# A change to a kernel

A Trainium2 kernel in raw Bass. Each change is traced through the code before it is run; then its result is given, and at the end why.

## The inputs

From the reference program:

~~~python
D_MODEL = 1024
BATCH = 1
SEQ = 2048
DEPTH = 1
EPS = 1e-6
HEAD_DIM = 64
GLA_HEADS = 4
GLA_DK = 48
GLA_DV = 96
GLA_WIDTH = GLA_HEADS * GLA_DV
GLA_GATE_RANK = 16
GLA_GATE_TEMP = 16.0
GLA_CHUNK = 64
LRU_WIDTH = 256
LRU_BLOCKS = 8
LRU_BLOCK = LRU_WIDTH // LRU_BLOCKS
LRU_C = 8.0
LRU_CONV = 4
SWA_HEADS = 6
SWA_WIDTH = SWA_HEADS * HEAD_DIM
DILATED_PATTERNS = ((128, 1), (512, 4), (2048, 16))
SWA_BLOCK = 128
ROPE_THETA = 500000.0
ROPE_DIM = HEAD_DIM // 4
MIX_WIDTH = GLA_WIDTH + LRU_WIDTH + SWA_WIDTH
FFN_DIM = 2816
FFN_CONV = 3
IN_SPLITS = (GLA_HEADS * GLA_DK, GLA_HEADS * GLA_DK, GLA_WIDTH, GLA_WIDTH, GLA_GATE_RANK,
             LRU_WIDTH, LRU_WIDTH, SWA_WIDTH, SWA_WIDTH, SWA_WIDTH)
IN_COLS = sum(IN_SPLITS)
kernel_name = 'hymba_style_gla_rglru_dilated_swa_trunk'
_drawn_inputs = setup_inputs
def setup_inputs(seed: int = 0) -> dict:
    key = jax.random.key(seed)
    ks = jax.random.split(key, 22)
    a0 = jax.random.uniform(ks[12], (DEPTH, LRU_WIDTH), jnp.float32, minval=0.9, maxval=0.999)
    a_base = a0 ** (1.0 / LRU_C)
    lru_lambda = jnp.log(a_base) - jnp.log1p(-a_base)
    return {
        'x': jax.random.normal(ks[0], (BATCH, SEQ, D_MODEL), jnp.float32),
        'norm_mix': _gain(ks[1], (DEPTH, D_MODEL)),
        'w_in': _normal(ks[2], (DEPTH, D_MODEL, IN_COLS), D_MODEL ** -0.5),
        'gla_w_gate': _normal(ks[3], (DEPTH, GLA_GATE_RANK, GLA_HEADS * GLA_DK), GLA_GATE_RANK ** -0.5),
        'gla_b_gate': _normal(ks[4], (DEPTH, GLA_HEADS * GLA_DK), 0.1),
        'gla_norm': _gain(ks[5], (DEPTH, GLA_DV)),
        'lru_conv_w': _normal(ks[6], (DEPTH, LRU_CONV, LRU_WIDTH), LRU_CONV ** -0.5),
        'lru_conv_b': _normal(ks[7], (DEPTH, LRU_WIDTH), 0.02),
        'lru_w_a': _normal(ks[8], (DEPTH, LRU_BLOCKS, LRU_BLOCK, LRU_BLOCK), LRU_BLOCK ** -0.5),
        'lru_b_a': _normal(ks[9], (DEPTH, LRU_WIDTH), 0.1),
        'lru_w_x': _normal(ks[10], (DEPTH, LRU_BLOCKS, LRU_BLOCK, LRU_BLOCK), LRU_BLOCK ** -0.5),
        'lru_b_x': _normal(ks[11], (DEPTH, LRU_WIDTH), 0.1),
        'lru_lambda': lru_lambda,
        'lru_norm': _gain(ks[13], (DEPTH, LRU_WIDTH)),
        'swa_norm': _gain(ks[14], (DEPTH, SWA_WIDTH)),
        'w_out': _normal(ks[15], (DEPTH, MIX_WIDTH, D_MODEL), MIX_WIDTH ** -0.5),
        'norm_ffn': _gain(ks[16], (DEPTH, D_MODEL)),
        'ffn_w_up': _normal(ks[17], (DEPTH, D_MODEL, 2 * FFN_DIM), D_MODEL ** -0.5),
        'ffn_conv_w': _normal(ks[18], (DEPTH, FFN_CONV, 2 * FFN_DIM), FFN_CONV ** -0.5),
        'ffn_conv_b': _normal(ks[19], (DEPTH, 2 * FFN_DIM), 0.02),
        'ffn_w_down': _normal(ks[20], (DEPTH, FFN_DIM, D_MODEL), FFN_DIM ** -0.5),
        'norm_final': _gain(ks[21], (D_MODEL,)),
    }
def setup_inputs(seed=0):
    import zlib
    import numpy as np
    out = dict(_drawn_inputs(seed))
    spreads = {}
    factors = {'gla_b_gate': 4.209, 'lru_b_a': 5.98, 'lru_b_x': 4.622, 'ffn_conv_b': 4.633}
    for name, (base, spread) in spreads.items():
        noise = np.random.default_rng([zlib.crc32(name.encode()), seed]).standard_normal(out[name].shape)
        drawn = base * np.exp(spread * noise) if base else spread * noise
        out[name] = __import__('jax').numpy.asarray(drawn.astype(out[name].dtype))
    for name, factor in factors.items():
        out[name] = (out[name] * factor).astype(out[name].dtype)
    return out
~~~

## The kernel

This version passes the check below. Parts that the changes do not touch are left out, as marked.

~~~python
from contextlib import ExitStack
import numpy as np
import concourse.bass as bass
from concourse import mybir
F32 = mybir.dt.float32
F32R = mybir.dt.float32r
BF16 = mybir.dt.bfloat16
ALU = mybir.AluOpType
ACT = mybir.ActivationFunctionType
AX = mybir.AxisListType
P = 128
D = 1024
KT = D // P
S = 2048
NB = 512
BLOCKS = S // NB
EPS = 1e-6
T_BI, T_BG, T_AQ, T_AK, T_AV, T_AR, T_CQ, T_CK, T_CV = 0, 2, 4, 6, 8, 11, 14, 17, 20
TILES = 23
GLR_ROW = 112
GH = 4
DK = 48
DV = 96
GP = GH // 2
CH = 128
CHUNKS = S // CH
RANK = 16
TEMP = 16.0
LIMIT = 80.0 * TEMP
AW = GH * DV
LW = 256
LT = LW // P
LTAPS = 4
C_TAP, C_BIAS, C_BA, C_BX, C_LAM, C_NORM = 0, 4, 5, 6, 7, 8
# ... lines 35 to 41 stand in the diff
    nc.clear_and_free_semaphores(used)
    nc.all_engine_barrier()
def product(pe, out, w_hi, w_lo, x_hi, x_lo, x_ready=None):
    n = len(w_hi)
    for k in range(n):
        if x_ready is not None:
            pe.wait_ge(x_ready[k % len(x_ready)], k // len(x_ready) + 1)
        pe.matmul(out, w_hi[k], x_hi[k], start=(k == 0), stop=False)
        pe.matmul(out, w_hi[k], x_lo[k], start=False, stop=False)
        last = pe.matmul(out, w_lo[k], x_hi[k], start=False, stop=(k == n - 1))
    return last
def mixer_front(nc, x_t, norm_gain, w_tiles, proj_t, gate_w, gate_b, chunk_starts, causal, ident, gla_gain, lr_consts, lr_gate_w, mix_t):
    with ExitStack() as ctx:
        used = []
        ctx.callback(free_semaphores, nc, used)
        def sb(name, shape, dt=F32):
            return ctx.enter_context(nc.sbuf_tensor(name, shape, dt))
        def sem(name):
            used.append(nc.alloc_semaphore(name))
            return used[-1]
        x_hi = sb("ip_x_hi", [P, KT, S], F32R)
        x_lo = sb("ip_x_lo", [P, KT, S], F32R)
        w_hi = sb("ip_w_hi", [P, 2, KT, P], F32R)
        w_lo = sb("ip_w_lo", [P, 2, KT, P], F32R)
        w_raw = sb("ip_w_raw", [P, KT, P])
        staged = sb("ip_staged", [P, 2, NB])
        rstd = sb("ip_rstd", [P, S])
        MAP = 62464
        sb("front_map", [P, MAP // 4])
        gain = sb("ip_gain", [P, KT])
        ones = sb("ip_ones", [P, P])
        eps = sb("ip_eps", [P, 1])
        def placed(name, shape, offset, dt=F32):
            return nc.alloc_sbuf_tensor_at(name, shape, dt, offset=FRONT_ORIGIN + offset)
        x_in = placed("ip_x_in", [P, 2, KT, NB], 0)
        squares = placed("ip_squares", [P, 3, NB], 32768)
        total = placed("ip_total", [P, 2, 2, NB], 38912)
        q_in = placed("gl_q_in", [P, 2, GP, CH], 0)
        k_in = placed("gl_k_in", [P, 2, GP, CH], 2048)
        v_in = placed("gl_v_in", [P, 2, 3, CH], 4096)
        low_rank = placed("gl_low_rank", [RANK, 2, CH], 7168)
        z = placed("gl_z", [P, GP, CH], 8192)
        z_abs = placed("gl_z_abs", [P, GP, CH], 9216)
        cum = placed("gl_cum", [P, GP, CH], 10240)
        to_mid = placed("gl_to_mid", [P, GP, CH], 11264)
        q_start = placed("gl_q_start", [P, 2, GP, CH], 12288)
        q_mid = placed("gl_q_mid", [P, 2, GP, CH], 14336)
        k_mid = placed("gl_k_mid", [P, 2, GP, CH], 16384)
        k_end = placed("gl_k_end", [P, 2, GP, CH], 18432)
        qk_border = placed("gl_qk_border", [P, 2, GP, CH], 20480)
        v_tok = placed("gl_v_tok", [P, AW], 22528)
        k_tok = placed("gl_k_tok", [P, GP, P], 24064)
        scores = placed("gl_scores", [P, GH, CH], 25088)
        state = placed("gl_state", [P, 2, GP, DV], 27136)
        w_gate = placed("gl_w_gate", [RANK, GP, P], 28672)
        starts = placed("gl_starts", [P, CH], 29696)
        keep = placed("gl_keep", [P, 2, CH], 30208, mybir.dt.uint32)
        idf = placed("gl_idf", [P, P], 31232)
        b_gate = placed("gl_b_gate", [P, GP], 31744)
        gl_gain = placed("gl_gain", [P, 3], 31776)
        e_end = placed("gl_e_end", [P, 2, GP], 31808)
        ss = placed("gl_ss", [P, 4, GH], 31840)
        gl_rstd = placed("gl_rstd", [P, 4, GH], 31904)
        lr_x = placed("lr_x", [P, LT, LTAPS - 1 + NB], 32768)
        root = placed("lr_root", [P, LT, NB], 32768)
        xc = placed("lr_xc", [P, LT, NB], 36896)
        r = placed("lr_r", [P, LT, NB], 40992)
        lr_rstd = placed("lr_rstd", [P, NB], 40992)
        i_x = placed("lr_i_x", [P, LT, NB], 45088)
        a2 = placed("lr_a2", [P, LT, NB], 49184)
        gate = placed("lr_gate", [P, LT, NB], 53280)
        lr_w = placed("lr_w", [P, LT, 2, P], 57376)
        c = placed("lr_c", [P, LT, C_NORM + 1], 59424)
        sp8 = placed("lr_sp8", [P, LT, 4], 59520)
# ... lines 116 to 183 left out
        exps_ready = sem("gl_exps_ready")
        end_saved = sem("gl_end_saved")
# ... lines 186 to 191 left out
        state_ready = sem("gl_state_ready")
# ... lines 193 to 233 left out
        def _(sp):
# ... lines 235 to 241 left out
                if b >= 2:
                    sp.wait_ge(x_ready, KT * (b - 1))
                    sp.wait_ge(square_ready, KT * (b - 1))
                if b == 0:
                    sp.dma_start(x_in[:, 0, 0:KT // 2, :], x_t[:, 0:KT // 2, blk(0)]).then_inc(x_first_loaded, 16)
                    sp.dma_start(x_in[:, 0, KT // 2:, :], x_t[:, KT // 2:, blk(0)]).then_inc(x_loaded[0], 16)
                else:
                    sp.dma_start(x_in[:, b % 2, :, :], x_t[:, :, blk(b)]).then_inc(x_loaded[b % 2], 16)
            def store(n):
                t, b = place(n)
                if is_gelu(n) or is_silu(n):
                    sp.wait_ge(curved, curves_up_to(n))
                else:
                    sp.wait_ge(bank_free, 8 + n + 1)
                sp.dma_start(proj_t[t][:, blk(b)], staged[:, n % 2, :]).then_inc(stored[n % 2], 16)
            def lr_load_consts():
                sp.wait_ge(sum_done, BLOCKS)
                sp.dma_start(c[:, :, :], lr_consts).then_inc(lr_consts_in, 16)
                sp.dma_start(lr_w[:, :, :, :], lr_gate_w).then_inc(lr_consts_in, 16)
            def lr_load_x(b):
                wait_landed(sp, 2 * b)
                wait_landed(sp, 2 * b + 1)
                if b:
                    sp.wait_ge(lr_h_ready, LT * b)
                    sp.dma_start(lr_x[:, :, :], proj_t[T_BI:T_BI + LT, :, b * NB - (LTAPS - 1):(b + 1) * NB].rearrange("g p s -> p g s")
                                 ).then_inc(lr_x_in, 16)
                else:
                    sp.wait_ge(lr_zeroed, 1)
                    sp.dma_start(lr_x[:, :, LTAPS - 1:], proj_t[T_BI:T_BI + LT, :, blk(0)].rearrange("g p s -> p g s")).then_inc(lr_x_in, 16)
            def lr_load_gate(b):
                wait_landed(sp, BLOCKS * (T_BG + LT - 1) + b)
                if b:
                    sp.wait_ge(lr_out_ready, LT * b)
                sp.dma_start(gate[:, :, :], proj_t[T_BG:T_BG + LT, :, blk(b)].rearrange("g p s -> p g s")).then_inc(lr_gate_in, 16)
            def lr_store(b):
                sp.wait_ge(lr_out_ready, LT * (b + 1))
                sp.dma_start(mix_t[3:5, :, blk(b)].rearrange("g p s -> p g s"), i_x[:, :, :]).then_inc(lr_stored, 16)
            def gl_load_consts():
                sp.wait_ge(x_ready, KT * BLOCKS)
                sp.wait_ge(sum_done, BLOCKS)
                for dst, src in ((w_gate[:, :, :], gate_w), (b_gate[:, :], gate_b), (starts[:, :], chunk_starts),
                                 (keep[:, :, :], causal), (idf[:, :], ident), (gl_gain[:, :], gla_gain)):
                    sp.dma_start(dst, src).then_inc(gl_consts_in, 16)
            def gl_load_low(j):
                at = slice(j * CH, (j + 1) * CH)
                wait_landed(sp, BLOCKS * T_AQ + j // 4)
                if j >= 2:
                    sp.wait_ge(z_ready, j - 1)
                sp.dma_start(low_rank[:, j % 2, :], proj_t[T_AQ, GLR_ROW:GLR_ROW + RANK, at]).then_inc(low_loaded[j % 2], 16)
            def gl_load_qkv(j):
                at = slice(j * CH, (j + 1) * CH)
                wait_landed(sp, BLOCKS * (T_AV + 2) + j // 4)
                if j >= 2:
                    sp.wait_ge(factors_ready, j - 1)
                    sp.wait_ge(turned, j - 1)
                for dst, t, tiles in ((q_in, T_AQ, GP), (k_in, T_AK, GP), (v_in, T_AV, 3)):
                    sp.dma_start(dst[:, j % 2, :, :], proj_t[t:t + tiles, :, at].rearrange("g p s -> p g s")).then_inc(qkv_loaded[j % 2], 16)
            def gl_load_r(j):
                at = slice(j * CH, (j + 1) * CH)
                wait_landed(sp, BLOCKS * (T_AR + 2) + j // 4)
                if j >= 2:
                    sp.wait_ge(gl_stored[j % 2], 16 * (j // 2))
                else:
                    sp.wait_ge(lr_stored, 16 * BLOCKS)
                sp.dma_start(r_in[:, j % 2, :, :], proj_t[T_AR:T_AR + 3, :, at].rearrange("g p s -> p g s")).then_inc(r_loaded[j % 2], 16)
            def gl_store(j):
                sp.wait_ge(out_ready, j + 1)
                sp.dma_start(mix_t[0:3, :, j * CH:(j + 1) * CH].rearrange("g p s -> p g s"), r_in[:, j % 2, :, :]).then_inc(gl_stored[j % 2], 16)
            load_weights(0)
            sp.dma_start(gain[:, :], norm_gain).then_inc(gain_in, 16)
            load_x(0)
            load_weights(1)
            load_x(1)
            load_x(2)
# ... lines 316 to 321 stand in the diff
                    lr_load_consts()
                if n == LR_AT[0] + 26:
                    gl_load_consts()
                for b in range(BLOCKS):
                    if n == LR_AT[b] - 3:
                        lr_load_x(b)
                    if n == LR_AT[b] + 2:
                        lr_load_gate(b)
                    if n == LR_AT[b] + 6:
                        lr_store(b)
# ... lines 332 to 341 stand in the diff
            for p in range(2):
                sp.wait_ge(stored[p], 16 + 16 * PROJECTS // 2)
            sp.wait_ge(lr_stored, 16 * BLOCKS)
            for p in range(2):
                sp.wait_ge(gl_stored[p], 16 * CHUNKS // 2)
        @block.gpsimd
        def _(pool):
            pool.wait_ge(gain_in, 16)
            def scale_weights(t):
                pool.wait_ge(w_loaded, 16 * (t + 1))
                pool.tensor_tensor(w_raw[:, :, :], w_raw[:, :, :], gain[:, :].unsqueeze(2).to_broadcast([P, KT, P]),
                                   ALU.mult).then_inc(w_scaled, 1)
            def gated_input(b):
                pool.wait_ge(lr_gates_ready, 2 * LT * (b + 1))
                pool.wait_ge(lr_conv, 3 * LT * (b + 1))
                pool.tensor_tensor(i_x[:, :, :], i_x[:, :, :], xc[:, :, :], ALU.mult).then_inc(lr_ix_ready, 1)
            def square_outputs(j):
                pool.wait_ge(o_ready, j + 1)
                if j:
                    pool.wait_ge(ss_ready, j)
                at = o_all[:, j % 4, :]
                pool.tensor_tensor(square[:, :], at, at, ALU.mult).then_inc(o_squared, 1)
            scale_weights(0)
            scale_weights(1)
            add_squares(pool, 0, 0)
            add_squares(pool, 1, 0)
            add_squares(pool, 2, 0)
            scale_weights(2)
            add_squares(pool, 3, 0)
            for n in range(PROJECTS):
                for j in range(CHUNKS):
                    if n == GL_AT[j] + 2:
                        square_outputs(j)
                if n % 4 == 3 and n // 4 + 2 < TILES and n >= 7:
                    scale_weights(n // 4 + 2)
                for b in range(BLOCKS):
                    if n == LR_AT[b] + 1:
                        gated_input(b)
        @block.scalar
        def _(act):
            def weights_high(t, p, multiplied):
                act.wait_ge(w_scaled, t + 1)
                if multiplied is not None:
                    act.wait_ge(product_done, multiplied)
                act.activation(w_hi[:, p, :, :], w_raw[:, :, :], ACT.Copy).then_inc(w_hi_ready, 1)
            def high(b):
                if b == 0:
                    act.wait_ge(x_first_loaded, 16)
                for k in range(KT):
                    if k == (KT // 2 if b == 0 else 0):
                        act.wait_ge(x_loaded[b % 2], 16 * (b // 2 + 1))
                    act.activation(x_hi[:, k, blk(b)], x_in[:, b % 2, k, :], ACT.Copy).then_inc(hi_ready, 1)
            def square_x(b):
                for k in range(KT):
                    n = KT * b + k
                    if n >= 3:
                        act.wait_ge(added[(n - 3) % 2], (n - 3) // 2 + 1)
                    act.activation(squares[:, n % 3, :], x_in[:, b % 2, k, :], ACT.Square).then_inc(square_ready, 1)
            def root_x(b):
                act.wait_ge(sum_done, b + 1)
                act.activation(rstd[:, blk(b)], banks[SUM_BANK[b]][:, :], ACT.Sqrt, bias=eps[:, :],
                               scale=1.0 / D).then_inc(std_ready, 1)
            def curve(n):
                act.wait_ge(bank_free, 8 + n + 1)
                at = staged[:, n % 2, :]
                act.activation(at, at, ACT.Gelu_apprx_tanh if is_gelu(n) else ACT.Silu).then_inc(curved, 1)
            def lr_softplus():
                act.wait_ge(lr_consts_in, 32)
                act.activation(sp8[:, :, 0:1], c[:, :, C_LAM:C_LAM + 1], ACT.Abs).then_inc(lr_small_act, 1)
                act.wait_ge(lr_small_act, 1)
                act.activation(sp8[:, :, 0:1], sp8[:, :, 0:1], ACT.Exp, scale=-1.0).then_inc(lr_small_act, 1)
                act.wait_ge(lr_small_act, 2)
                act.activation(sp8[:, :, 1:2], sp8[:, :, 0:1], ACT.Ln, bias=1.0).then_inc(lr_small_act, 1)
            def lr_tap(b):
                act.wait_ge(lr_x_in, 16 * (b + 1))
                if b:
                    act.wait_ge(lr_hg_ready, b)
                    act.wait_ge(lr_carried, b)
                for m in range(LT):
                    act.activation(xc[:, m, :], lr_x[:, m, LTAPS - 1:], ACT.Identity, bias=c[:, m, C_BIAS:C_BIAS + 1],
                                   scale=c[:, m, LTAPS - 1:LTAPS]).then_inc(lr_tapped, 1)
            def lr_sigmoids(b):
                act.wait_ge(lr_gates_done, b + 1)
                if b:
                    act.wait_ge(lr_stored, 16 * b)
                    act.wait_ge(lr_out_ready, LT * b)
                for m in range(LT):
                    for s, (dst, bias) in enumerate(((r, C_BA), (i_x, C_BX))):
                        act.activation(dst[:, m, :], banks[2 + 2 * m + s][:, :], ACT.Sigmoid,
                                       bias=c[:, m, bias:bias + 1]).then_inc(lr_gates_ready, 1)
            def lr_decay(b):
                act.wait_ge(lr_small, 4)
                act.wait_ge(lr_gates_ready, 2 * LT * (b + 1))
                act.wait_ge(lr_conv, 3 * LT * (b + 1))
                for m in range(LT):
                    act.activation(root[:, m, :], r[:, m, :], ACT.Tanh, scale=sp8[:, m, 2:3]).then_inc(lr_tanh_ready, 1)
                act.wait_ge(lr_tanh_ready, LT * (b + 1))
                for m in range(LT):
                    act.activation(r[:, m, :], r[:, m, :], ACT.Exp, scale=sp8[:, m, 3:4]).then_inc(lr_a_ready, 1)
                act.wait_ge(lr_a_ready, LT * (b + 1))
                if b:
                    act.wait_ge(lr_sums_done, b)
                act.activation(a2[:, :, :], r[:, :, :], ACT.Square).then_inc(lr_a2_ready, 1)
            def lr_roots(b):
                act.wait_ge(lr_power_ready, b + 1)
                act.activation(root[:, :, :], root[:, :, :], ACT.Sqrt).then_inc(lr_root_ready, 1)
            def lr_squares(b):
                act.wait_ge(lr_hg_ready, b + 1)
                act.activation(a2[:, :, :], gate[:, :, :], ACT.Square).then_inc(lr_sq_ready, 1)
            def lr_std(b):
                act.wait_ge(lr_sums_done, b + 1)
                act.wait_ge(lr_h_ready, LT * (b + 1))
                act.activation(lr_rstd[:, :], banks[6][:, :], ACT.Sqrt, bias=eps[:, :], scale=1.0 / LW).then_inc(lr_std_ready, 1)
            def gl_gate(j):
                act.wait_ge(z_ready, j + 1)
                if j == 0:
                    act.wait_ge(gl_consts_in, 16 * 6)
                else:
                    act.wait_ge(cum_ready, GP * j)
                for m in range(GP):
                    ins = act.activation(z[:, m, :], k_bank[:, GP * P + m * CH:GP * P + (m + 1) * CH], ACT.Identity, bias=b_gate[:, m:m + 1])
                ins.then_inc(z_copied, 1)
                act.wait_ge(z_copied, j + 1)
                if j:
# ... lines 466 to 471 stand in the diff
            def gl_exps(j):
                if j >= 2:
                    act.wait_ge(o_done, j - 1)
                    act.wait_ge(scores_done, j - 1)
                act.wait_ge(cum_ready, GP * (j + 1))
                act.activation(q_start[:, j % 2, :, :], cum[:, :, :], ACT.Exp, scale=1.0 / TEMP).then_inc(exps_ready, 1)
                act.wait_ge(mid_ready, j + 1)
                act.activation(q_mid[:, j % 2, :, :], to_mid[:, :, :], ACT.Exp, scale=1.0 / TEMP).then_inc(exps_ready, 1)
                act.activation(k_mid[:, j % 2, :, :], to_mid[:, :, :], ACT.Exp, scale=-1.0 / TEMP).then_inc(exps_ready, 1)
                act.wait_ge(ends_ready, 3 * (j + 1))
                act.activation(k_end[:, j % 2, :, :], k_end[:, j % 2, :, :], ACT.Exp, scale=1.0 / TEMP).then_inc(exps_ready, 1)
                act.activation(qk_border[:, j % 2, :, :], qk_border[:, j % 2, :, :], ACT.Exp, scale=1.0 / TEMP).then_inc(exps_ready, 1)
            def gl_tokens(j):
                act.wait_ge(turned, j + 1)
                if j:
                    act.wait_ge(o_done, j)
                    act.wait_ge(update_done, j)
                act.activation(v_tok[:, :], v_bank[:, 0:AW], ACT.Copy)
                act.activation(k_tok[:, :, :], k_bank[:, 0:GP * P].rearrange("p (m k) -> p m k", m=GP), ACT.Copy).then_inc(tok_ready, 1)
            def gl_output(j):
                act.wait_ge(o_done, j + 1)
                if j >= 4:
                    act.wait_ge(o_n_ready, j - 3)
                    act.wait_ge(o_squared, j - 3)
                else:
                    act.wait_ge(lr_stored, 16 * BLOCKS)
                for b in range(2):
                    ins = act.activation(o_all[:, j % 4, :].rearrange("p (m b v) -> p m b v", m=GP, b=2)[:, :, b, :],
                                         s_bank[b][:, GP * CH:GP * (CH + DV)].rearrange("p (m v) -> p m v", m=GP), ACT.Copy)
                ins.then_inc(o_ready, 1)
            def gl_std(j):
                act.wait_ge(ss_ready, j + 1)
                if j >= 4:
                    act.wait_ge(o_n_ready, j - 3)
                act.activation(gl_rstd[:, j % 4, :], ss[:, j % 4, :], ACT.Ln, bias=eps[:, :], scale=1.0 / DV).then_inc(ln_ready, 1)
                act.wait_ge(ln_ready, j + 1)
                act.activation(gl_rstd[:, j % 4, :], gl_rstd[:, j % 4, :], ACT.Exp, scale=-0.5).then_inc(gl_rstd_ready, 1)
            weights_high(0, 0, None)
            high(0)
            weights_high(1, 1, None)
            square_x(0)
            high(1)
            square_x(1)
            act.wait_ge(consts_ready, 2)
            high(2)
            high(3)
            square_x(2)
            root_x(0)
            square_x(3)
            root_x(1)
            root_x(2)
            weights_high(2, 0, FIRST - 1)
            root_x(3)
            for n in range(FIRST, PROJECTS + 1):
                for j in range(CHUNKS):
                    if n == GL_AT[j] + 1:
                        gl_tokens(j)
                    if n == GL_AT[j] + 2:
                        gl_output(j)
                if is_gelu(n - 1) or is_silu(n - 1):
                    curve(n - 1)
                for j in range(CHUNKS):
                    if n == GL_AT[j] - 3:
                        gl_gate(j)
                if n % 4 == 0 and n // 4 + 1 < TILES:
                    weights_high(n // 4 + 1, (n // 4 + 1) % 2, n)
                for b in range(BLOCKS):
                    if n == LR_AT[b] - 2:
                        if b == 0:
                            lr_softplus()
                        lr_tap(b)
                    if n == LR_AT[b] + 1:
                        lr_sigmoids(b)
                        lr_decay(b)
# ... lines 546 to 551 left out
                for j in range(CHUNKS):
                    if n == GL_AT[j] - 3:
                        gl_exps(j)
                    if n == GL_AT[j] + 3:
                        gl_std(j)
        @block.vector
        def _(dve):
# ... lines 559 to 580 left out
                dve.memset(lr_x[:, :, 0:LTAPS - 1], 0.0).then_inc(lr_zeroed, 1)
            def lr_softplus():
                dve.wait_ge(lr_small_act, 3)
                dve.tensor_scalar(sp8[:, :, 2:3], c[:, :, C_LAM:C_LAM + 1], -1.0, 0.0, ALU.mult, ALU.max).then_inc(lr_small, 1)
                dve.wait_ge(lr_small, 1)
                dve.tensor_tensor(sp8[:, :, 1:2], sp8[:, :, 1:2], sp8[:, :, 2:3], ALU.add).then_inc(lr_small, 1)
                dve.wait_ge(lr_small, 2)
                dve.tensor_scalar(sp8[:, :, 2:3], sp8[:, :, 1:2], 8.0, None, ALU.mult).then_inc(lr_small, 1)
                dve.tensor_scalar(sp8[:, :, 3:4], sp8[:, :, 1:2], -8.0, None, ALU.mult).then_inc(lr_small, 1)
            def lr_convolve(b):
                dve.wait_ge(lr_tapped, LT * (b + 1))
                for t in range(LTAPS - 1):
                    for m in range(LT):
                        if t:
                            dve.wait_ge(lr_conv, 3 * LT * b + LT * (t - 1) + m + 1)
                        dve.scalar_tensor_tensor(out=xc[:, m, :], in0=lr_x[:, m, t:t + NB], scalar=c[:, m, t:t + 1], in1=xc[:, m, :],
                                                 op0=ALU.mult, op1=ALU.add).then_inc(lr_conv, 1)
            def lr_power(b):
                dve.wait_ge(lr_a2_ready, b + 1)
                dve.wait_ge(lr_tanh_ready, LT * (b + 1))
                dve.scalar_tensor_tensor(out=root[:, :, :], in0=a2[:, :, :], scalar=1.0, in1=root[:, :, :], op0=ALU.add,
                                         op1=ALU.mult).then_inc(lr_power_ready, 1)
            def lr_recur(b):
                dve.wait_ge(lr_root_ready, b + 1)
                dve.wait_ge(lr_ix_ready, b + 1)
                dve.tensor_tensor(root[:, :, :], root[:, :, :], i_x[:, :, :], ALU.mult).then_inc(lr_u_ready, 1)
                dve.wait_ge(lr_u_ready, b + 1)
                if b:
                    dve.wait_ge(lr_carried, b)
                for m in range(LT):
                    dve.tensor_tensor_scan(xc[:, m, :], r[:, m, :], root[:, m, :], carry[:, m:m + 1] if b else 0.0,
                                           ALU.mult, ALU.add).then_inc(lr_h_ready, 1)
                dve.wait_ge(lr_h_ready, LT * (b + 1))
                dve.tensor_copy(carry[:, :], xc[:, :, NB - 1:NB].rearrange("p m o -> p (m o)")).then_inc(lr_carried, 1)
                dve.wait_ge(lr_gate_in, 16 * (b + 1))
                dve.tensor_tensor(gate[:, :, :], xc[:, :, :], gate[:, :, :], ALU.mult).then_inc(lr_hg_ready, 1)
            def lr_normalise(b):
                dve.wait_ge(lr_std_ready, b + 1)
                dve.reciprocal(lr_rstd[:, :], lr_rstd[:, :]).then_inc(lr_rstd_ready, 1)
                dve.wait_ge(lr_rstd_ready, b + 1)
                dve.wait_ge(lr_sq_ready, b + 1)
                for m in range(LT):
                    dve.scalar_tensor_tensor(out=i_x[:, m, :], in0=gate[:, m, :], scalar=c[:, m, C_NORM:C_NORM + 1],
                                             in1=lr_rstd[:, :], op0=ALU.mult, op1=ALU.mult).then_inc(lr_out_ready, 1)
            def gl_zero():
                dve.memset(scores[:, :, :], 0.0).then_inc(gl_zeroed, 1)
                dve.memset(state[:, 0, :, :], 0.0).then_inc(gl_zeroed, 1)
                dve.wait_ge(gl_zeroed, 2)
                dve.wait_ge(gl_consts_in, 16 * 6)
            def halves(x):
                return x.rearrange("p m (c i) -> p (m c) i", i=64)
            def gl_decays(j):
                dve.wait_ge(z_ln_ready, j + 1)
                dve.scalar_tensor_tensor(out=z[:, :, :], in0=z[:, :, :], scalar=0.0, in1=z_abs[:, :, :], op0=ALU.min,
                                         op1=ALU.subtract).then_inc(log_ready, 1)
                dve.wait_ge(log_ready, j + 1)
                if j:
                    dve.wait_ge(exps_ready, 5 * j)
                    dve.wait_ge(ends_ready, 3 * j)
                for m in range(GP):
                    dve.tensor_tensor_scan(cum[:, m, :], starts[:, :], z[:, m, :], 0.0, ALU.mult, ALU.add).then_inc(cum_ready, 1)
                dve.wait_ge(cum_ready, GP * (j + 1))
                mid = halves(cum[:, :, :])[:, :, 31:32].to_broadcast([P, 2 * GP, 64])
                dve.tensor_tensor(halves(to_mid[:, :, :]), halves(cum[:, :, :]), mid, ALU.subtract).then_inc(to_mid_ready, 1)
                dve.wait_ge(to_mid_ready, j + 1)
                dve.tensor_scalar(to_mid[:, :, :], to_mid[:, :, :], LIMIT, -LIMIT, ALU.min, ALU.max).then_inc(mid_ready, 1)
                if j >= 2:
                    dve.wait_ge(turned, j - 1)
                    dve.wait_ge(scores_done, j - 1)
                end = cum[:, :, CH - 1:CH].to_broadcast([P, GP, CH])
                dve.tensor_tensor(k_end[:, j % 2, :, :], end, cum[:, :, :], ALU.subtract).then_inc(ends_ready, 1)
                border = cum[:, :, 63:64].to_broadcast([P, GP, 64])
                dve.tensor_tensor(qk_border[:, j % 2, :, 0:64], border, cum[:, :, 0:64], ALU.subtract).then_inc(ends_ready, 1)
                dve.tensor_tensor(qk_border[:, j % 2, :, 64:CH], cum[:, :, 64:CH], border, ALU.subtract).then_inc(ends_ready, 1)
# ... lines 655 to 660 stand in the diff
                    return dve.scalar_tensor_tensor(out=at, in0=x, scalar=scale, in1=at, op0=ALU.mult, op1=ALU.mult)
                dve.wait_ge(exps_ready, 5 * j + 1)
                dve.tensor_copy(e_end[:, p, :], q_start[:, p, :, CH - 1:CH].rearrange("p m o -> p (m o)")).then_inc(end_saved, 1)
                dve.wait_ge(exps_ready, 5 * j + 2)
                scaled(q_mid[:, p, :, :], q)
                dve.wait_ge(exps_ready, 5 * j + 3)
                dve.tensor_tensor(k_mid[:, p, :, :], k, k_mid[:, p, :, :], ALU.mult)
                dve.wait_ge(exps_ready, 5 * j + 4)
                dve.tensor_tensor(k_end[:, p, :, :], k, k_end[:, p, :, :], ALU.mult)
                dve.wait_ge(exps_ready, 5 * j + 5)
                dve.tensor_tensor(qk_border[:, p, :, 0:64], k[:, :, 0:64], qk_border[:, p, :, 0:64], ALU.mult)
                scaled(qk_border[:, p, :, 64:CH], q[:, :, 64:CH])
                dve.wait_ge(end_saved, j + 1)
                scaled(q_start[:, p, :, :], q).then_inc(factors_ready, 1)
            def gl_mask(j):
                dve.wait_ge(scores_done, j + 1)
                if j:
                    dve.wait_ge(o_done, j)
                for b in range(2):
                    sc = scores[:, :, :].rearrange("p (m b) i -> p m b i", b=2)[:, :, b, :]
                    ps = s_bank[b][:, 0:GP * CH].rearrange("p (m i) -> p m i", m=GP)
                    dve.copy_predicated(sc[0:64], keep[0:64, :, :], ps[0:64])
                    ins = dve.copy_predicated(sc[64:128, :, 64:CH], keep[64:128, :, 64:CH], ps[64:128, :, 64:CH])
                ins.then_inc(scores_ready, 1)
            def gl_advance(j):
                dve.wait_ge(update_done, j + 1)
                dve.wait_ge(end_saved, j + 1)
                if j:
                    dve.wait_ge(state_ready, j)
                    dve.wait_ge(o_done, j)
                for m in range(GP):
                    ins = dve.scalar_tensor_tensor(out=state[:, (j + 1) % 2, m, :], in0=state[:, j % 2, m, :], scalar=e_end[:, j % 2, m:m + 1],
                                                   in1=st_bank[:, m * DV:(m + 1) * DV], op0=ALU.mult, op1=ALU.add)
                ins.then_inc(state_ready, 1)
            def gl_sum_squares(j):
                dve.wait_ge(o_squared, j + 1)
                if j >= 4:
                    dve.wait_ge(ln_ready, j - 3)
                dve.tensor_reduce(ss[:, j % 4, :], square[:, :].rearrange("p (h v) -> p h v", v=DV), AX.X, ALU.add).then_inc(ss_ready, 1)
            def gl_scale_outputs(j):
                dve.wait_ge(gl_rstd_ready, j + 1)
                if j:
                    dve.wait_ge(o_turned, j)
                dve.tensor_tensor(o_n[:, :].rearrange("p (h v) -> p h v", v=DV), o_all[:, j % 4, :].rearrange("p (h v) -> p h v", v=DV),
                                  gl_rstd[:, j % 4, :].unsqueeze(2).to_broadcast([P, GH, DV]), ALU.mult).then_inc(o_n_ready, 1)
            def gl_gate_outputs(j):
                dve.wait_ge(o_turned, j + 1)
                dve.wait_ge(r_loaded[j % 2], 16 * (j // 2 + 1))
                for g in range(3):
                    at = r_in[:, j % 2, g, :]
                    ins = dve.scalar_tensor_tensor(out=at, in0=turn_bank[:, g * CH:(g + 1) * CH], scalar=gl_gain[:, g:g + 1], in1=at,
                                                   op0=ALU.mult, op1=ALU.mult)
                ins.then_inc(out_ready, 1)
            weights_low(0, 0)
            low(0)
            weights_low(1, 1)
            add_squares(dve, 0, 1)
            low(1)
            add_squares(dve, 1, 1)
            low(2)
            low(3)
            for b in range(BLOCKS):
                if b + 2 < BLOCKS:
                    add_squares(dve, b + 2, 1)
                if b == 3:
                    weights_low(2, 0)
                invert_x(b)
                for n in range(2 * b, 2 * b + 2):
                    drain(n)
            for n in range(FIRST, PROJECTS + 1):
                if n == FIRST:
                    lr_zero()
                if n == GL_AT[0] - 5:
                    gl_zero()
                for j in range(CHUNKS):
                    if n == GL_AT[j] + 1:
                        gl_mask(j)
                    if n == GL_AT[j] + 2:
                        gl_advance(j)
                    if n == GL_TURN_AT[j] + 1:
                        gl_gate_outputs(j)
# ... lines 742 to 754 stand in the diff
                    if n == LR_AT[b] - 1:
                        if b == 0:
                            lr_softplus()
                        lr_convolve(b)
                    if n == LR_AT[b] + 2:
                        lr_power(b)
                    if n == LR_AT[b] + 3:
                        lr_recur(b)
                    if n == LR_AT[b] + 6:
                        lr_normalise(b)
                if n < PROJECTS:
                    drain(n)
        @block.tensor
        def _(pe):
            pe.wait_ge(consts_ready, 2)
            def project(n):
                t, b = place(n)
                p = t % 2
                if n < FIRST:
                    if b == 0:
                        pe.wait_ge(w_ready, t + 1)
                    elif t == 0:
                        pe.wait_ge(x_ready, KT * (b + 1))
                    if n == FIRST - 1:
                        pe.wait_ge(std_ready, 2)
                    pe.wait_ge(bank_free, 8)
                else:
                    if b == 0:
                        pe.wait_ge(w_ready, t + 1)
                    if n < FIRST + 2:
                        pe.wait_ge(std_ready, 3 + b)
                        pe.wait_ge(bank_free, 8 + b + 1)
                    else:
                        pe.wait_ge(bank_free, n + 7)
                product(pe, banks[bank_of(n)][:, :],
                        [w_hi[:, p, k, :] for k in range(KT)], [w_lo[:, p, k, :] for k in range(KT)],
                        [x_hi[:, k, blk(b)] for k in range(KT)], [x_lo[:, k, blk(b)] for k in range(KT)],
                        (x_ready,) if n == 0 else None).then_inc(product_done, 1)
            def sum_squares(b):
                for odd in range(2):
                    pe.wait_ge(added[odd], KT // 2 * (b + 1))
                if b >= 2:
                    pe.wait_ge(bank_free, 8 + b - 1)
                elif b:
                    pe.wait_ge(std_ready, 1)
                for odd in range(2):
                    ins = pe.matmul(banks[SUM_BANK[b]][:, :], ones[:, :], total[:, b % 2, odd, :], start=(odd == 0),
                                    stop=(odd == 1))
                ins.then_inc(sum_done, 1)
            def lr_gates(b):
                pe.wait_ge(lr_conv, 3 * LT * (b + 1))
                if b:
                    pe.wait_ge(lr_gates_ready, 2 * LT * b)
                else:
                    pe.wait_ge(lr_consts_in, 32)
                    pe.wait_ge(bank_free, 8 + FIRST)
                for m in range(LT):
                    for s in range(2):
                        ins = pe.matmul(banks[2 + 2 * m + s][:, :], lr_w[:, m, s, :], xc[:, m, :], start=True, stop=True)
                ins.then_inc(lr_gates_done, 1)
            def lr_sums(b):
                pe.wait_ge(lr_sq_ready, b + 1)
                if b:
                    pe.wait_ge(lr_std_ready, b)
                for m in range(LT):
                    ins = pe.matmul(banks[6][:, :], ones[:, :], a2[:, m, :], start=(m == 0), stop=(m == LT - 1))
                ins.then_inc(lr_sums_done, 1)
            def gl_gate(j, turns):
                pe.wait_ge(low_loaded[j % 2], 16 * (j // 2 + 1))
                if j == 0:
                    pe.wait_ge(gl_consts_in, 16 * 6)
                    pe.wait_ge(lr_gates_ready, 2 * LT * BLOCKS)
                else:
                    pe.wait_ge(z_copied, j)
# ... lines 829 to 856 left out
            def gl_update(j):
                pe.wait_ge(tok_ready, j + 1)
                if j:
                    pe.wait_ge(state_ready, j)
# ... lines 861 to 887 left out
            for n in range(PROJECTS):
# ... lines 889 to 895 left out
                if n in GL_TURN_AT:
                    gl_turn_outputs(GL_TURN_AT.index(n))
                if n - 1 in GL_AT:
                    gl_update(GL_AT.index(n - 1))
                    gl_output(GL_AT.index(n - 1))
                if n in GL_AT:
                    gl_turn(GL_AT.index(n), gates)
                    turns += 1
                    gl_inner(GL_AT.index(n))
                if n + 4 in GL_AT:
                    gl_gate(GL_AT.index(n + 4), turns)
# ... lines 907 to 2406 left out
~~~

## The check

Each version is built for the chip and then run in the instruction-level simulator with its race detector on. The run must end, and the outputs must be finite and agree with the reference within bounds. A version can fail by a data race, a semaphore race, a deadlock, NaN or inf, wrong values, a read of memory that it has not written, or a refusal by the build. The simulator fills memory that was never written with NaN and refuses most reads of bytes that still belong to an earlier tile. The race detector takes semaphore waits and drains, with what follows from them, as order. Queue order serves between TensorE's matmuls and transposes, except in the row-tile case below; on another engine it does not order a compute instruction's write after an earlier compute instruction's read, whatever the distance. It also counts as data races, when nothing orders them, two engines on one PSUM bank and 32-partition quadrant, reads included; two matmuls from different row tiles of one tiling mode into one bank and quadrant; and two Pool instructions in which different Q7 cores both read or both write the same 16 partitions, the cores being counted from each operand's start partition. A wait on an engine's compute instruction covers its earlier compute instructions. Most reads of SBUF or PSUM bytes last written under another tensor's name are refused, padding included.

## Change 1, to the kernel above

~~~diff
--- before.py
+++ after.py
@@ -35,7 +35,7 @@
 PROJECTS = TILES * BLOCKS
 FIRST = 2 * BLOCKS
 LR_AT = [12 + 7 * b for b in range(BLOCKS)]
-GL_AT = [45 + 11 * c // 4 for c in range(CHUNKS)]
+GL_AT = [45 + 2 * c for c in range(CHUNKS)]
 GL_TURN_AT = [max(GL_AT[c] + 4, 54 + c) for c in range(CHUNKS)]
 FRONT_ORIGIN = 165888
 def free_semaphores(nc, used):
@@ -316,6 +316,11 @@
             load_x(3)
             load_weights(2)
             for n in range(PROJECTS):
+                for j in range(CHUNKS):
+                    if n == GL_AT[j] - 5:
+                        gl_load_low(j)
+                    if n == GL_AT[j] - 4:
+                        gl_load_qkv(j)
                 if n % 4 == 2 and 6 <= n and n // 4 + 2 < TILES:
                     load_weights(n // 4 + 2)
                 if n == LR_AT[0] - 4:
@@ -332,10 +337,6 @@
                 for j in range(CHUNKS):
                     if n == GL_TURN_AT[j] + 1:
                         gl_store(j)
-                    if n == GL_AT[j] - 5:
-                        gl_load_low(j)
-                    if n == GL_AT[j] - 2:
-                        gl_load_qkv(j)
                     if n == GL_TURN_AT[j]:
                         gl_load_r(j)
                 store(n)
@@ -466,6 +467,7 @@
                     act.wait_ge(log_ready, j)
                 act.activation(z_abs[:, :, :], z[:, :, :], ACT.Abs).then_inc(z_abs_ready, 1)
                 act.wait_ge(z_abs_ready, j + 1)
+                act.preload_act_table_set("natural_log_exp_and_others")
                 act.activation(z_abs[:, :, :], z_abs[:, :, :], ACT.Exp, scale=-1.0).then_inc(z_exp_ready, 1)
                 act.wait_ge(z_exp_ready, j + 1)
                 act.activation(z_abs[:, :, :], z_abs[:, :, :], ACT.Ln, bias=1.0).then_inc(z_ln_ready, 1)
@@ -655,6 +657,8 @@
             def gl_factors(j):
                 p = j % 2
                 dve.wait_ge(qkv_loaded[p], 16 * PER_LOAD * (j // 2 + 1))
+                if j >= 2:
+                    dve.wait_ge(state_ready, j - 1)
                 q, k = q_in[:, p, :, :], k_in[:, p, :, :]
                 scale = DK ** -0.5
                 def scaled(at, x):
@@ -742,13 +746,12 @@
                     if n == GL_AT[j] + 3:
                         gl_sum_squares(j)
                 for j in range(CHUNKS):
+                    if n == GL_TURN_AT[j]:
+                        gl_scale_outputs(j)
                     if n == GL_AT[j] - 2:
                         gl_factors(j)
-                for j in range(CHUNKS):
                     if n == GL_AT[j] - 3:
                         gl_decays(j)
-                    if n == GL_TURN_AT[j]:
-                        gl_scale_outputs(j)
                 if n % 4 == 1 and n // 4 + 1 < TILES and n >= 9:
                     weights_low(n // 4 + 1, (n // 4 + 1) % 2)
                 for b in range(BLOCKS):
~~~

### Trace

1. Diff.
 - `GL_AT` becomes 45, 47, ..., 75; `GL_TURN_AT` becomes 54, 55, 56, 57, 58, 59, 61, 63, ..., 79.
 - SP: `gl_load_low` (n = GL_AT-5) and `gl_load_qkv` (now -4, formerly -2) move to the top of each trip, before `store(n)`.
 - ACT: a table preload before the Exp of `gl_gate`.
 - DVE: `gl_factors` waits `state_ready >= j-1` when j >= 2.
 - DVE: one loop now holds `gl_scale_outputs`, `gl_factors`, `gl_decays`.

2. Does any moved load read unlanded data? `gl_load_qkv(0)` runs at SP n=41 and waits for landing 40; `store(40)` was issued one trip before. Chunk 4 loads at 49 and needs 41; chunk 15 loads at 71 and needs 43. `gl_load_low(0)` at 40 needs 16. `gl_load_r(0)` at 54 needs 52; chunk 15 at 79 needs 55. All those stores come earlier on SP.

3. Does the earlier q/k/v load overwrite live bytes? q_in lies over x_in. `gl_load_consts` at SP n=38 waited `x_ready` 32 and `sum_done` 4, before 40 and 41. Later slots wait `factors_ready, j-1` and `turned, j-1`, covering DVE's reads and the turn of j-2. Low rank still waits `z_ready, j-1`. Those guards travelled with the calls.

4. Can SP now block before a store that its own wait needs? At n=45, load 2 waits `turned` 1, from PE turn 0 at n=45. Project 45 needs `bank_free` 52, which is drain 43, whose staged slot needs store 41. SP has issued stores through 44. Middle: at SP 59, load 9 waits turn 7 at PE 59. PE first meets output turn 5, fed by DVE scale 5 at 59. That needs ACT `gl_std(5)` at 58, and DVE's preceding `gl_gate_outputs(4)` needs the r load of SP 58. No edge returns to SP 59. Last: load 15 at 71 waits turn 13, at PE 71; same shape.

5. Two-trip spacing on even trips, for j=7, n=60. ACT runs tokens 7, gate 9, weights_high, std 6, exps 9. Exps 9 waits `o_done` 8 and `scores_done` 8. PE output 7 is at PE 60, mask 7 at DVE 60 before decays 9, and tokens 7 is already done on ACT. `weights_high` waits product 60, meaning project 59. No circle.

6. PE `gl_gate(j+2, turns)` now falls at n=GL_AT[j], right after turn j, and both use k_bank. Could z writes collide with ACT's `k_tok` read? The deciding wait lies in left-out lines 829-856; `turns` is incremented before the call, so its count includes turn j. If it waits for tokens j at ACT n=GL_AT[j]+1, ACT first needs curve GL_AT[j]-1 and output j-1, whose PE work is at GL_AT[j]-1. That can complete. The printed `z_copied` wait, count j+2, comes from ACT at GL_AT[j]-1. For j=0: PE 45, ACT gate 1 at 44.

7. Rings at the new pace. `o_all`: output 4 at ACT 55 waits `o_n_ready` 1, scale 0 at DVE 54. Output 15 at ACT 77 waits scale 11, at DVE 71. `ss` waits `ln_ready, j-3`; `gl_rstd` waits `o_n_ready, j-3`. `square` is guarded by `ss_ready, j`: square 2 at Pool 51 needs sum 1 at DVE 50. Pool's weight scaling for ACT 52 follows square 2, which needs ACT output 2 at 51, not ACT 52.

8. `e_end`: factors j writes slot j%2, which advance j-2 reads. Advance j-2 is at GL_AT[j-2]+2 = GL_AT[j]-2, the same trip as factors j. `gl_advance` stands in the preceding loop, so the new wait is satisfiable: for j=2, both at 47, count 1. It orders the old read before the new write, which DVE queue order alone would leave open.

9. DVE reordering. Factors fall on odd trips and decays on even ones, so they never share a trip. Scale runs ahead of later chunks: at 59 it needs std 5 from ACT 58. At 55 it needs std 1 from ACT 50. Output turn 1 at PE 55 may wait for gate_outputs 0, which DVE performs before scale 1.

10. The state, token, mask and k_end waits are counts by chunk: advance waits `o_done, j`, tokens wait `o_done` and `update_done`, decays wait `turned, j-1`. They hold at any spacing.

11. The preload names a set that holds both exp and ln, per the Trainium skill's ScalarE page. It touches no tensor, and the following Exp and Ln match. Whether the builder accepts the call is not shown.

12. Forecast: no race or cycle follows from the printed lines. The riskiest new access is the `e_end` overwrite at two-trip spacing, closed by `dve.wait_ge(state_ready, j - 1)`. Residual doubt is the unseen k_bank waits and the preload call.

Verdict before the run: it passes the check (chance of passing: 79 in 100).

### Result

The version passed the check. It also gave the right result on a Trainium2 chip.

## Why change 1 passed

A near version failed with a data race:

~~~text
RaceCondition: Single-core race (core 0)
WRITE(gl_e_end_75) without proper synchronization with prior op READ(gl_e_end_75) which is DVE instruction #224, but this WRITE is only synchronized with DVE instructions through #218.
[cut]
~~~

From that version to this one:

~~~diff
--- before.py
+++ after.py
@@ -658,4 +658,6 @@
                 p = j % 2
                 dve.wait_ge(qkv_loaded[p], 16 * PER_LOAD * (j // 2 + 1))
+                if j >= 2:
+                    dve.wait_ge(state_ready, j - 1)
                 q, k = q_in[:, p, :, :], k_in[:, p, :, :]
                 scale = DK ** -0.5
~~~

`gl_factors(j)` writes `e_end[:, j % 2, :]`, the slot that `gl_advance(j - 2)` reads as its scalar. With `GL_AT` at a spacing of two, both fall in one DVE trip: at n = 47 for j = 2, advance first. The added `dve.wait_ge(state_ready, j - 1)` is met by the last instruction of that advance, so both of its reads are finished before the `tensor_copy` overwrites the slot.

The near version lacks only this wait. Its message names a write and an earlier DVE read of `gl_e_end`, #224, synchronised only through #218; the pair is likely this copy and an advance read. The neighbouring waits do not help. `end_saved` in the advance orders the older write before the read, and the Exp waits in `gl_factors` trace back to `gl_decays(2)`, issued at n = 46.

The earlier kernel had no such wait. Two chunks there were five or six trips apart, so `gl_decays(j)` came after `gl_advance(j - 2)`, and its own `dve.wait_ge(log_ready, j + 1)` covered the advance. For j = 2 both were at n = 47, advance first, with factors at 48.

The deciding rule is the check's: on DVE, queue order does not order a write after an earlier read, while a wait on an engine's compute instruction covers its earlier compute instructions.

The trace in hindsight. The forecast was right. Step 8 decided it: it found the shared slot, the common trip and the new wait, count 1 at j = 2. It did not say that the removed distance had let the waits of `gl_decays` cover the advance. Step 6 rested on the left-out k_bank waits, step 2 on the left-out body of `wait_landed`, and step 11 left builder acceptance of the preload open. The pass settles that the preload builds and that those hidden waits suffice for this schedule in the simulator; the chip run gave the right result.

To carry over. When chunks of a software pipeline move closer together, recount for each double-buffered slot whether a wait still stands between the last read by chunk j - 2 and the write by chunk j on the same Vector queue, since a wait inside an unrelated stage may have been the only cover.
